# Differential attention plus gated linear attention with input and output projections

A Trainium2 kernel in Tile, and a series of changes to it. Each change is traced through the code, then its result is given.

The input projection splits each matrix into blocks and forms seven products per column pair, each operand held as a high and a low float32r part. `sp` prefetches weight blocks into the four-slot `raw` tag, `act` and `dve` turn them into `ring` tiles, and pinned PE matmuls accumulate in PSUM banks taken from the `free` list. `step` combines the products and sends the projected blocks to DRAM scratch, while `go` interleaves the `gla` generators and `wo_step`, which prepares the output weights. Attention then runs `scores`, `turn` and `weigh`, and the output projection sums mixed tiles against `wo`. Tile supplies semaphores and slots, and `keep_in_program_order` and `issue_after` add explicit order.

## The inputs

The reference program's inputs, by name, type and shape:

~~~text
x: float32 [1, 1024, 1024]
pre_norm_g: float32 [1, 1024]
post_norm_g: float32 [1, 1024]
w_in: float32 [1, 1024, 7184]
w_gk_up: float32 [1, 16, 512]
b_gk: float32 [1, 512]
lambda_q1: float32 [1, 64]
lambda_k1: float32 [1, 64]
lambda_q2: float32 [1, 64]
lambda_k2: float32 [1, 64]
attn_subln_g: float32 [1, 128]
gla_norm_g: float32 [1, 256]
w_out: float32 [1, 2048, 1024]
~~~

## The kernel

This version passes the check below. Parts that the changes do not touch are left out, as marked.

~~~python
from contextlib import ExitStack, nullcontext
import concourse.bass as bass
import concourse.tile as tile
from concourse import mybir
from concourse.masks import make_identity
from concourse._compat import with_exitstack
F32 = mybir.dt.float32
F32R = mybir.dt.float32r
AF = mybir.ActivationFunctionType
ALU = mybir.AluOpType
PSUM = bass.MemoryType.PSUM
P = 128
S = 1024
D = 1024
NT = S // P
KT = D // P
HB = 4
DA_HEADS = 8
GLA_HEADS = 4
EPS = 1e-6
BIG = 1e30
LAM_INIT = 0.2
QA, KA, VA, GA, QB, KB, VB, GB, GKL = 0, 1024, 2048, 3072, 4096, 4608, 5120, 6144, 7168
GK_RANK = 16
QSCALE = 128.0 ** -0.5
# ... lines 26 to 43 left out
):
    nc = tc.nc
    act, dve, pool, pe, sp = nc.scalar, nc.vector, nc.gpsimd, nc.tensor, nc.sync
    def fp(t):
        return t.bitcast(F32)
    def cols(half):
        return slice(half * 512, half * 512 + 512)
    const = ctx.enter_context(tc.tile_pool(name="const", bufs=1))
    pre_g = const.tile([P, KT], F32, name="pre_g")
    ident = const.tile([P, P], F32, name="ident")
    make_identity(nc, ident)
    eps_t = const.tile([P, 1], F32, name="eps_t")
    pool.memset(eps_t, EPS)
    ones = const.tile([P, P], F32R, name="ones")
    pool.memset(fp(ones), 1.0)
    NZ = 512
    maskt = const.tile([P, NZ + P], F32, name="maskt")
# ... lines 61 to 65 left out
    dsteps = [const.tile([P, NT], F32, name=f"dstep{g}") for g in range(GLA_HEADS)]
    bgk = const.tile([P, GLA_HEADS], F32, name="bgk")
    sub_g = const.tile([P, 1], F32, name="sub_g")
    gla_g = const.tile([P, 2], F32, name="gla_g")
    lam = const.tile([P, 1], F32, name="lam")
    lams = const.tile([P, 2], F32, name="lams")
# ... lines 72 to 84 left out
    psum = ctx.enter_context(tc.tile_pool(name="psum", bufs=1, space=PSUM))
    def bank(i, shape, name):
        return psum.tile(shape, F32, tag=f"b{i}", name=name)
    free = list(range(8))
    def take_bank(shape, name):
        i = free.pop(0)
        return bank(i, shape, name), i
    def mm(*a, **k):
        tc.keep_in_program_order(pe.matmul(*a, **k))
    def tr(dst, src):
        tc.keep_in_program_order(pe.transpose(dst, src, ident))
    edge = ctx.enter_context(tc.tile_pool(name="edge", bufs=1, side="right"))
    pool.memset(edge.tile([P, 120], F32, name="edge"), 0.0)
    hw = ctx.enter_context(tc.tile_pool(name="hw", bufs=1, side="right", reuse_waits="tile"))
    hpool_cm = tc.tile_pool(name="hpool", bufs=1, side="right")
    hpool = hpool_cm.__enter__()
    H = {}
    def block(n):
        if n not in H:
            pool_h, pieces = (hpool, 1) if n in ("s3", "s4") else (hw, 2)
            H[n] = [
                [
                    pool_h.tile(
# ... lines 108 to 114 left out
    def at(part, j):
        per = HB // len(part)
        return part[j // per][:, j % per]
    for n in ("h11", "h12"):
        block(n)
    kp = ctx.enter_context(tc.tile_pool(name="kp", bufs=1))
    ap_cm = tc.tile_pool(name="ap", bufs=1)
    ap = ap_cm.__enter__()
    def t2k(tag, bufs, name, dt=F32, shape=(P, 512)):
        return ap.tile(list(shape), dt, tag=tag, name=name, bufs=bufs)
    def t_c(name, dt=F32):
        return t2k("c", 4, name, dt)
    def t_st(name, dt=F32):
        return t2k("st", 4, name, dt)
# ... lines 129 to 133 left out
    for h in (0, 4):
        pairs += [("VA", h, VA + h * P), ("VA", h + 2, VA + h * P + 256)]
        pairs += [(n, h + 2, c + h * P + 256) for n, c in (("KA", KA), ("QA", QA)) if not h]
        pairs += [(n, 4, c + 512) for n, c in (("KA", KA), ("QA", QA)) if h]
    pairs += [("GA", g, GA + g * P) for g in range(0, DA_HEADS, 2)]
    pairs += [("KA", 6, KA + 768), ("QA", 6, QA + 768)]
    def wide(p):
        return pairs[p][0] in ("VA", "VB")
    raws = {}
    def load_raw(p, halves=(0, 1)):
        if p >= len(pairs):
            return
        c0 = pairs[p][2]
        for kh in halves:
            if kh not in raws.setdefault(p, {}):
                r = ap.tile([P, HB, 256], F32, tag="raw", name="w_raw", bufs=4)
                rows = slice(kh * 512, kh * 512 + 512)
                sp.dma_start(r, w_in[0, rows, c0 : c0 + 256].rearrange("(k p) c -> p k c", p=P))
                raws[p][kh] = r
    EARLY = 5
    order = [(0, 1), (1, 1), (0, 2), (1, 2), (2, 1), (3, 1), (2, 2), (3, 2), (4, 1), (4, 2)]
    n_early = len(order)
    y, z = len(pairs) - 2, len(pairs) - 1
    groups = []
    for p in range(y):
        if wide(p) and p % 2:
            groups[-1].append(p)
        else:
            groups.append([p])
    for prev, group in zip([[]] + groups, groups):
        for n in (1, 2, 5, 6, 4, 7):
            if (group[0], n) not in order[:n_early]:
                order += [(p, n) for p in group]
            if n == (7 - len(group) if group[0] < EARLY else 2):
                order += [(p, 3) for p in prev]
    i = order.index((1, 4))
    order[i : i + 2] = order[i + 1], order[i]
    order += [(y, 1), (y, 2), (y - 1, 3), (y, 5), (z, 1), (z, 2), (z, 5), (y, 6), (z, 6), (y, 4)]
    order += [(y, 7), (z, 4), (z, 7), (y, 3), (z, 3)]
    LEAD = 8
    ws, ws_wide, early = {}, {}, {}
    def load_early(p):
        c0 = pairs[p][2]
        if wide(p):
            early[p] = [kp.tile([P, HB, 256], F32, tag=f"ks{i}", name="w_early") for i in range(2)]
        else:
            r = kp.tile([P, 2, HB, P], F32, tag="ks0", name="w_early")
            early[p] = [r[:, 0], r[:, 1]]
        for kh, r in enumerate(early[p]):
            rows = slice(kh * 512, kh * 512 + 512)
            n = 256 if wide(p) else P
            sp.dma_start(r, w_in[0, rows, c0 : c0 + n].rearrange("(k p) c -> p k c", p=P))
    def prepare(i):
        if i >= len(order) or i in ws:
            return
        if i < 4:
            act_ins, dve_ins = normed[0][:2]
            with tc.issue_after(act_ins.ins), tc.issue_after(dve_ins.ins):
                make_weights(i)
        else:
            make_weights(i)
    def fetch_raw(p, n, i):
        if not wide(p):
            load_raw(p)
            if i >= n_early:
                load_raw(p + 1)
        elif p >= 4 or p == 0:
            load_raw(p)
            if p and n == 1:
                load_raw(p + 1)
            if n == 4:
                load_raw(p + 2, (0,))
                if p == 0:
                    load_raw(3, (0,))
            elif n == 7:
                if p == 0:
                    load_raw(3, (1,))
                else:
                    load_raw(p + 2, (1,))
        else:
            if n == 5:
                load_raw(2, (1,))
            elif n == 4:
                load_raw(4, (0,))
            elif n == 7:
                load_raw(4, (1,))
    def make_weights(i):
        p, n = order[i]
        if wide(p) and p % 2:
            ws[i] = ws_wide[p - 1, n]
            return
        if p in early and n < 3:
            src = early[p][n - 1]
        else:
            fetch_raw(p, n, i)
            if wide(p):
                (b11, b21), (b12, b22) = ([raws[q].get(kh) for kh in range(2)] for q in (p, p + 1))
            else:
                top, bot = raws[p][0], raws[p][1]
                b11, b12 = top[:, :, :P], top[:, :, P:]
                b21, b22 = bot[:, :, :P], bot[:, :, P:]
            def sub(dst, a, b):
                dve.tensor_tensor(dst, a, b, ALU.subtract)
                return dst
            if n == 5:
                src = sub(b11, b12, b11)
            elif n == 6:
                src = sub(b11, b22, b11)
            elif n == 4:
                src = sub(b21, b21, b11)
            elif n == 7:
                src = sub(b12, b22, b12)
            else:
                src = {1: b11, 2: b21, 3: b22}[n]
        if wide(p):
            w = [ap.tile([P, HB, 256], F32R, tag="ring", name="w", bufs=NRING) for _ in range(2)]
            ws_wide[p, n] = w
        else:
            w2 = ap.tile([P, 2, HB, P], F32R, tag="ring", name="w", bufs=NRING)
            w = [w2[:, 0], w2[:, 1]]
        act.copy(w[0], src)
        dve.tensor_tensor(w[1], src, fp(w[0]), ALU.subtract)
        ws[i] = w
    LEFT = {1: "h11", 2: "h12", 3: "s4", 4: "h22", 5: "s1", 6: "s2", 7: "s3"}
    NRING = 5
    def multiply(i, ps, start):
        p, n = order[i]
        hi, lo = H[LEFT[n]]
        w = ws.pop(i)
        if not wide(p):
            for j, (a, b) in enumerate(((0, hi), (1, hi), (0, lo))):
                for k in range(HB):
                    mm(
                        ps, w[a][:, k, :], at(b, k),
                        start=(start and j == 0 and k == 0), stop=(j == 2 and k == HB - 1),
                        skip_group_check=not start,
                    )
            return
        for j, (a, b) in enumerate(((0, hi), (1, hi), (0, lo))):
            for k in range(HB):
                for t in range(2):
                    c = (p % 2 * 2 + t) * P
                    mm(
                        ps[:, t * 256 : t * 256 + 256], at(b, k)[:, c : c + P], w[a][:, k, :],
                        start=(start and j == 0 and k == 0 and t == 0),
                        stop=(j == 2 and k == HB - 1), skip_group_check=True,
                    )
    decs = {}
    def take(kind, n, half, unit, c):
        cs = cols(half)
        if kind in ("QA", "KA"):
            h = n + unit
            ending = made[0] > len(order) - LEAD
            if ending and order[made[0] - 1][1] == 7:
                raw = ap.tile([P, 2, 512], F32R, tag="raw", name="qk_st", bufs=4)
                hi, lo = raw[:, 0], raw[:, 1]
            else:
                hi, lo = t_st("qk_hi", F32R), c.bitcast(F32R)
            scale = -0.125 if kind == "QA" else 1.0
            act.activation(hi, c, AF.Copy, scale=scale)
            dve.scalar_tensor_tensor(lo, c, scale, fp(hi), ALU.mult, ALU.subtract)
            d = qk_d["q" if kind == "QA" else "k"][h]
            for t, src in enumerate((hi, lo)):
                for m in range(2):
                    ins = sp.dma_start(d[m, t, :, cs], fp(src)[64 * m : 64 * m + 64])
                    if ending:
                        tc.keep_in_program_order(ins)
        elif kind in ("GA", "GB"):
            g = t_st("g")
            act.activation(g, c, AF.Exp, scale=-1.0)
            act.activation(g, g, AF.Ln, bias=1.0)
            act.activation(g, g, AF.Exp, scale=-1.0)
            dve.tensor_tensor(c, c, g, ALU.mult)
            d = g_d[n + unit] if kind == "GA" else gg_d[n][unit]
            sp.dma_start(d[:, cs], c)
        elif kind == "QB":
            g = n + unit
            e_q, _ = decs[g]
            qd = t_st("gqd")
            dve.scalar_tensor_tensor(c, c, QSCALE, e_q[:, cs], ALU.mult, ALU.mult)
            dve.tensor_tensor(
                qd.rearrange("p (n i) -> p n i", i=P),
                c.rearrange("p (n i) -> p n i", i=P),
                dsteps[g][:, half * 4 : half * 4 + 4].unsqueeze(2).to_broadcast([P, 4, P]),
                ALU.mult,
            )
            for t, src in enumerate((c, qd)):
                sp.dma_start(gq_d[g][t, :, cs], src)
        else:
            g = n + unit
            dve.tensor_tensor(c, c, decs[g][1][:, cs], ALU.mult)
            sp.dma_start(gq_d[g][2, :, cs], c)
    def take_values(p, half, unit, p0, p1):
        kind, n, _ = pairs[p - p % 2]
        tiles = slice(half * 4 + p % 2 * 2, half * 4 + p % 2 * 2 + 2)
        p0, p1 = (t.rearrange("p (n u c) -> p u n c", u=2, c=P) for t in (p0, p1))
        if kind == "VB":
            st = t_st("gv_st").rearrange("p (u n c) -> p u n c", u=2, c=P)
            dve.tensor_tensor(st, p0, p1, ALU.add)
            for u in range(2):
                sp.dma_start(gv_d[n + unit][u, :, tiles, :], st[:, u])
        else:
            c, hi = t_c("c"), t_st("v_hi", F32R)
            c, hi, lo = (
                t.rearrange("p (u n c) -> p u n c", u=2, c=P) for t in (c, hi, c.bitcast(F32R))
            )
            dve.tensor_tensor(c, p0, p1, ALU.add)
            act.copy(hi, c)
            dve.tensor_tensor(lo, c, fp(hi), ALU.subtract)
            for t, src in enumerate((hi, lo)):
                for u in range(2):
                    sp.dma_start(v_d[n + 2 * unit + u][t, :, tiles, :], fp(src[:, u]))
    sums = {}
    def step(i):
        p, n = order[i]
        kind, m, _ = pairs[p]
        def snap(k, ps):
            other = k == "s3" and (wide(p) or p >= len(pairs) - 2)
            b[k] = t_c("s") if other else t2k("s", 4, "s")
            act.copy(b[k], ps)
        b = sums.setdefault(p, {})
        name = {1: "x", 2: "y", 5: "z", 6: "x", 4: "y", 7: "x", 3: "z"}[n]
        if n in (1, 2, 4, 5):
            b[name], b["i" + name] = take_bank([P, 512], name)
        ps = b[name]
        multiply(i, ps, n not in (6, 7, 3))
        def done(half, unit, p0, p1):
            if wide(p):
                return take_values(p, half, unit, p0, p1)
            c = t_c("c")
            dve.tensor_tensor(c, p0, p1, ALU.add)
            take(kind, m, half, unit, c)
        if n == 1:
            snap("s1", ps)
        elif n == 2:
            done(0, 0, ps, b["s1"])
            free.append(b["iy"])
        elif n == 6:
            snap("s2", ps)
        elif n == 7:
            snap("s3", ps)
            free.append(b["ix"])
            done(1, 1, b["z"], b["s3"])
            done(1, 0, b["y"], b["s3"])
            free.append(b["iy"])
        elif n == 3:
            done(0, 1, ps, b["s2"])
            free.append(b["iz"])
    dec_n = [0]
    def t_dec(name):
        dec_n[0] += 1
        return kp.tile([P, S], F32, tag=("k0", "k1", "q0", "q1")[dec_n[0] % 4], name=name)
    xs, x2 = [], []
    def load_x(st):
        if st < 4:
            if st % 2 == 0:
                tag = ("s3_hi0", "s3_lo0")[st // 2]
                x2.append(hpool.tile([P, 2, D], F32, tag=tag, name="x2"))
            xt = x2[-1][:, st % 2, :]
        else:
            xt = t_dec("xt")
        sp.dma_start(xt, x[0, st * P : (st + 1) * P, :])
        xs.append(xt)
    def scale_x(st, cs, engine=pool):
        x_cs = xs[st][:, cs]
        return engine.tensor_scalar(x_cs, x_cs, norms[st], 1.0, ALU.mult, ALU.mult)
    norms, normed = {}, []
    def norm_x(*sts):
        n = len(sts)
        ssq = const.tile([P, 4, n], F32, tag=f"ssq{sts[0]}", name="ssq", bufs=1)
        for i, st in enumerate(sts):
            junk = hw.tile([P, D], F32, tag=("s2_hi0", "s2_lo0")[st % 2], name="junk")
            ins = act.activation(
                junk, xs[st], AF.Square, scale=D**-0.5, accum_out=ssq[:, 0, i : i + 1]
            )
            if n == 1:
                tc.keep_in_program_order(ins)
        pin = tc.keep_in_program_order if n == 1 else None
        normed[:] = [rstd(nc, ssq[:, :, :n], ssq[:, 0, :n], eps_t, pin)]
        for i, st in enumerate(sts):
# ... lines 414 to 431 left out
    def put(ps, k, dst, j):
        hi, lo = dst
        act.activation(at(hi, j), ps, AF.Copy, scale=pre_g[:, k : k + 1])
        dve.scalar_tensor_tensor(
            at(lo, j), ps, pre_g[:, k : k + 1], fp(at(hi, j)), ALU.mult, ALU.subtract
        )
    f1 = [hpool.tile([P, HB, 512], F32, tag=f"s4_{n}0", name=f"f1{n}") for n in ("hi", "lo")]
    def first(h):
# ... lines 440 to 445 left out
        for j in range(HB):
            put(ps[j][0], h * HB + j, (hi, lo), j)
            if h:
                act.activation(f1[h][:, j], ps[j][0], AF.Copy, scale=pre_g[:, h * HB + j : h * HB + j + 1])
            else:
                pool.tensor_tensor(f1[h][:, j], fp(at(hi, j)), fp(at(lo, j)), ALU.add)
            free.append(ps[j][1])
    def parts(n, j, f):
        hi, lo = block(n)
        act.copy(at(hi, j), f)
        dve.tensor_tensor(at(lo, j), f, fp(at(hi, j)), ALU.subtract)
    def blocks(j):
        pss = []
        for k in (j, j + HB):
            ps, i = take_bank([P, 512], "xT")
            for n in range(4):
                tr(ps[:, n * P : (n + 1) * P], xs[4 + n][:, k * P : (k + 1) * P])
            pss.append(ps)
            free.append(i)
        k = j + HB
        h21 = t_c("h21")
        act.activation(h21, pss[0], AF.Copy, scale=pre_g[:, j : j + 1])
        put(pss[1], k, block("h22"), j)
        s1 = t_c("s1")
        dve.scalar_tensor_tensor(s1, pss[1], pre_g[:, k : k + 1], h21, ALU.mult, ALU.add)
        parts("s1", j, s1)
        h11 = f1[0][:, j]
        dve.tensor_tensor(h21, h11, h21, ALU.subtract)
        dve.tensor_tensor(h11, s1, h11, ALU.subtract)
        parts("s2", j, h11)
        parts("s3", j, h21)
    made = [0]
    fill = []
    wo_todo = [(e % 16, dh) for e in range(8, 24) for dh in range(2)]
    wo_open = []
    def wo_step(n):
        if n in (1, 6) and wo_open:
            e, dh, raw = wo_open.pop()
            hi = t_c("wo_hi", F32R)
            act.copy(hi, raw)
            lo = raw.bitcast(F32R)
            dve.tensor_tensor(lo, raw, fp(hi), ALU.subtract)
            for t, src in enumerate((hi, lo)):
                sp.dma_start(wod[e][t][:, cols(dh)], fp(src))
        if n in (2, 4) and wo_todo:
            e, dh = wo_todo.pop(0)
            raw = ap.tile([P, 512], F32, tag="t4", name="wo_raw", bufs=1)
            sp.dma_start(raw, w_out[0, e * P : (e + 1) * P, cols(dh)])
            wo_open.append((e, dh, raw))
    def go(n):
        for _ in range(n):
            i = made[0]
            if i == len(order):
                return
            made[0] = i + 1
            for a in range(4):
                prepare(i + a)
            step(i)
            if order[i][0] > EARLY and not (wide(order[i][0]) and order[i][0] % 2):
                wo_step(order[i][1])
            if fill and next(fill[0], 0) == 0:
                fill.pop(0)
    prepare(0)
# ... lines 509 to 521 left out
    s4 = [kp.tile([P, 2, 512], F32, tag=f"k{i}", name="s4") for i in range(2)]
    for j in range(HB):
        dve.tensor_tensor(s4[j // 2][:, j % 2], f1[1][:, j], f1[0][:, j], ALU.subtract)
    for j in range(HB):
        parts("s4", j, s4[j // 2][:, j % 2])
    gkl = kp.tile([P, S], F32R, tag="ks0", name="gkl")
    ku = kp.tile([P, 2, 512], F32R, tag="ks1", name="ku")
    up, keep = ku[:, 0], fp(ku)[:, 1]
    def low_rank():
        R = GK_RANK
        pool.memset(keep, 1.0)
        pool.memset(keep.rearrange("p (c i) -> p c i", i=64)[:, :, 0:1], 0.0)
        gk_up = t_c("gk_up")[:R]
        sp.dma_start(gk_up, w_gk_up[0])
        wl2 = kp.tile([P, KT + HB, 64], F32R, tag="q0", name="wl2")
# ... lines 537 to 572 left out
    def decay(g):
# ... lines 574 to 589 left out
        last = const.tile([P, NT, 2], F32, tag="last", name="last", bufs=2)
# ... lines 591 to 626 left out
    def gla_loads(g, half):
        if g < GLA_HEADS and (g, half) not in loaded:
            cs = cols(half)
            kq = kp.tile([P, 2, 512], F32, tag="q0", name="kq")
            v = kp.tile([P, 2, 4, P], F32, tag="k0", name="gv")
            qd = kp.tile([P, 512], F32, tag="q1", name="gqd")
# ... lines 633 to 639 left out
    def gla(g):
        u = None
        for half in range(2):
            cs = cols(half)
            kq, v, qd = gla_loads(g, half)
            gates = kp.tile([P, 2, 512], F32, tag="ks1", name="gg")
            yield
            o = kp.tile([P, 2, 512], F32, tag="ks0", name="go")
            an = kp.tile([P, 2, 4, P], F32, tag="k1", name="gan")
            a, kn = an[:, 0], an[:, 1]
            pa, ib = take_bank([P, 4, P], "pa")
            for i in range(4):
                c = slice(i * P, i * P + P)
                mm(pa[:, i, :], kq[:, 0, c], kq[:, 1, c], start=True, stop=True)
            free.append(ib)
            act.copy(a, pa)
            pool.affine_select(
                a, a, [[0, 4], [1, P]], ALU.is_ge, 0.0, base=0, channel_multiplier=-1
            )
            pk, ib = take_bank([P, 4, P], "pk")
            for i in range(4):
                tr(pk[:, i, :], kq[:, 0, i * P : i * P + P])
            free.append(ib)
            act.copy(kn, pk)
            for t in range(2):
                sp.dma_start(gates[:, t], gg_d[g][t, :, cs])
# ... lines 666 to 669 left out
            for m in range(2):
                kv, ib = take_bank([P, 2, 256], "kv")
                n = half * 4 + 2 * m
                for i in range(min(2, NT - 1 - n)):
                    for t in range(2):
                        mm(
                            kv[:, i, t * P : (t + 1) * P], kn[:, 2 * m + i, :],
                            v[:, t, 2 * m + i, :], start=True, stop=True,
                        )
                for i in range(min(2, NT - 1 - n)):
                    u1, u = u, ap.tile([P, 256], F32, tag="gu", name="gu", bufs=5)
                    if u1 is None:
                        dve.tensor_copy(u, kv[:, i])
                    else:
                        dve.scalar_tensor_tensor(
                            u, u1, dsteps[g][:, n + i : n + i + 1], kv[:, i], ALU.mult, ALU.add
                        )
                    us.append(u)
                free.append(ib)
            yield
            yield
            for m in range(2):
                po, ib = take_bank([P, 2, 256], "gpo")
                for i in range(2):
                    c = slice((2 * m + i) * P, (2 * m + i + 1) * P)
                    for t in range(2):
                        oc = po[:, t, i * P : (i + 1) * P]
                        mm(
                            oc, v[:, t, 2 * m + i, :], a[:, 2 * m + i, :],
                            start=True, stop=(us[2 * m + i] is None),
                        )
                        if us[2 * m + i] is not None:
                            u_t = us[2 * m + i][:, t * P : (t + 1) * P]
                            mm(oc, u_t, qd[:, c], start=False, stop=True)
                act.copy(o[:, :, m * 256 : m * 256 + 256], po)
                free.append(ib)
            yield
            gla_loads(*((g, 1) if half == 0 else (g + 1, 0)))
            sqs = kp.tile([P, 2, 512], F32, tag="k1", name="sqs")
            for t in range(2):
                act.activation(sqs[:, t], o[:, t], AF.Square)
            sq = t_c("sq")
            dve.tensor_tensor(sq, sqs[:, 0], sqs[:, 1], ALU.add)
            hl = kp.tile([P, 2, 512], F32R, tag="k1", name="sq_hl")
            act.copy(hl[:, 0], sq)
            dve.tensor_tensor(hl[:, 1], sq, fp(hl[:, 0]), ALU.subtract)
            yield
            yield
            yield
            ms, ib = take_bank([P, 512], "gms")
            for i in range(2):
                mm(ms, ones, hl[:, i], start=(i == 0), stop=(i == 1))
            r = t_c("r")
            act.activation(r, ms, AF.Ln, bias=eps_t, scale=1.0 / 256)
# ... lines 724 to 726 left out
            for t in range(2):
# ... lines 728 to 734 left out
                for i, src in enumerate((m_hi[:, t], m_lo)):
                    sp.dma_start(
                        mixe[half * 4 : half * 4 + 4, i, :, 2 * g + t, :].rearrange("s p c -> p s c"),
                        fp(src).rearrange("p (s c) -> p s c", c=P),
                    )
            yield
    def chain(*streams):
        for st in streams:
            yield from st
    def load_qk(h, n, half):
        if h % 2 and half == 0 and n != "q":
            t = smps[0].tile([P, 2, 512], F32R, tag=f"{n}0", name=f"{n}0")
        else:
            t = kp.tile([P, 2, 512], F32R, tag=f"{n}{half}", name=f"{n}{half}")
        for m in range(2):
            d = qk_d["q" if n == "q" else "k"][h][m, :, :, cols(half)]
            if n != "ks":
                ins = sp.dma_start(fp(t[:, m]), d.rearrange("t p s -> (t p) s"))
            else:
                for i in range(2):
                    ins = sp.dma_start(fp(t[64 * i : 64 * i + 64, m]), d[1 - i])
        qk_load[:] = [ins.ins]
        qk[h, n, half] = t
    qk, smps, qk_load = {}, [], []
    go(order.index((12, 5)) - made[0])
    fill.append(chain(*(gla(g) for g in range(GLA_HEADS))))
    go(len(order) - made[0] - LEAD)
    for _ in fill[0] if fill else ():
        pass
# ... lines 764 to 768 left out
    load_qk(0, "q", 0)
    E, wo = D // P, {}
    md = mixd.rearrange("(e p) s -> p e s", p=P)
    def weights(e):
        i = e % 8
        wo[e] = [
            hw.tile(
                [P, D], F32R, tag=f"{('h11', 'h12', 's1', 'h22')[i // 2]}_{n}{i % 2}", name=f"wo_{n}"
            )
            for n in ("hi", "lo")
        ]
        for t in range(2):
            ins = sp.dma_start(fp(wo[e][t]), wod[e][t])
            if E + 6 <= e < 2 * E:
                tc.keep_in_program_order(ins)
    n_mix = [0]
    def mix_tiles():
        n_mix[0] += 1
        return [
            hw.tile([P, 8, P], F32R, tag=f"s2_{n}{n_mix[0] % 2}", name=f"m_{n}")
            for n in ("hi", "lo")
        ]
    def mix(st):
        part = mix_tiles()
        for t in range(2):
            ins = sp.dma_start(fp(part[t]), mixe[st, t])
            if st < 2:
                tc.keep_in_program_order(ins)
        return part
    for e in range(E, E + 6):
# ... lines 799 to 804 left out
    go(3)
    assert not wo_todo and not wo_open
    ap_cm.__exit__(None, None, None)
    hpool_cm.__exit__(None, None, None)
    order_b = list(free)
    assert len(order_b) == 8
    SC, TR, PO, Y = order_b[:3], order_b[3:5], order_b[5], order_b[6:]
    def merge(*streams):
        now = [st[0] for st in streams]
        live = [iter(st[3]) for st in streams]
        until = [None] * len(streams)
        while any(live):
            ready = [i for i, it in enumerate(live) if it and (until[i] is None or until[i]())]
            i = min(ready, key=lambda i: now[i])
            now[i] = max(now[i], min(now[k] for k in ready))
            c = next(live[i], None)
            until[i] = None
            if c is None:
                live[i] = None
            elif callable(c):
                until[i] = c
            else:
                begin, end, cost, _ = streams[i]
                now[i] += c * (end - begin) / cost
    smp_cm = tc.tile_pool(name="sm", bufs=1, reuse_waits="tile")
    smp = smp_cm.__enter__()
    smps.append(smp)
    pp = ctx.enter_context(tc.tile_pool(name="pp", bufs=1, side="right", reuse_waits="tile"))
    stored, last_mix = [], {}
    def pin(first, ins):
        if first:
            tc.keep_in_program_order(ins)
    def parts_of(n):
        return [(0, max(n, 256))] if n <= 512 else [(0, 512), (512, max(n, 768))]
    def load_v(h):
        v = [smp.tile([P, NT, P], F32R, tag="v", name=f"v{t}", bufs=4) for t in range(2)]
        for t in range(2):
            with tc.issue_after(qk_load[0]) if h else nullcontext():
                ins = sp.dma_start(fp(v[t]), v_d[h][t])
            if h == 0:
                tc.keep_in_program_order(ins)
        return v
    v_first = load_v(0)
    n_sc, n_tr = [0], [0]
    def sc_bank(name, shape):
        n_sc[0] += 1
        return bank(SC[n_sc[0] % 3], shape, name)
    def tr_bank(name, shape):
        n_tr[0] += 1
        return bank(TR[n_tr[0] % 2], shape, name)
    w, used, scored, opened = {}, set(), [], {}
    def scores(h, qb):
        n = (qb + 1) * P
        qc = slice(qb % 4 * P, qb % 4 * P + P)
        st = const.tile([P, 6], F32, tag="stt", name="stt", bufs=4)
        p0 = pp.tile([P, n], F32, tag=f"p0_{qb}", name="p0", bufs=1 + (qb > 5))
        p1 = smp.tile([P, S], F32, tag="p1", name="p1", bufs=2)
        for m, p in enumerate((p0, p1)):
            q = qk[h, "q", qb // 4][:, m, qc]
            parts = parts_of(n)
            if h == DA_HEADS - 1 and (qb, m) in ((1, 1), (0, 0), (0, 1)):
                parts = [(0, 512)]
            for i, (a, b) in enumerate(parts):
                sc = sc_bank("sc", [P, 512])
                for j, name in enumerate(("k", "ks")):
                    for half in range(2):
                        lo, hi = max(a, half * 512), min(b, half * 512 + 512)
                        if lo < hi:
                            mm(
                                sc[:, lo - a : hi - a], q,
                                qk[h, name, half][:, m, lo - half * 512 : hi - half * 512],
                                start=(j == 0), stop=(j == 1),
                            )
                e = min(b, n)
                last = i == len(parts) - 1
                behind = tc.issue_after(lowest[0]) if (h, qb) == (0, NT - 2) else nullcontext()
                with behind:
# ... lines 882 to 922 left out
    def blocks_of(kt, half):
        return range(max(kt - 4 * half, 0), 4)
    def turn(h, half, kts):
        pt = tr_bank("wtr", [P, 512])
        n = 0
        for kt in kts:
            for i in blocks_of(kt, half):
                tr(pt[:, n : n + P], w[h, 4 * half + i][:, kt * P : (kt + 1) * P])
                n += P
        hi = smp.tile([P, 512], F32R, tag="wt_hi", name="wt_hi", bufs=3)
        lo = smp.tile([P, 512], F32R, tag="wt_lo", name="wt_lo", bufs=3)
        act.copy(hi[:, :n], pt[:, :n])
        dve.tensor_tensor(lo[:, :n], pt[:, :n], fp(hi[:, :n]), ALU.subtract)
        return hi, lo
    def weigh(po, half, kts, v, wt):
        hi, lo = wt
        n = 0
        for kt in kts:
            ns = len(blocks_of(kt, half)) * P
            for i, (a, b) in enumerate(((v[0], hi), (v[1], hi), (v[0], lo))):
                mm(
                    po[:, 512 - ns :], a[:, kt, :], b[:, n : n + ns],
                    start=(kt == 0 and i == 0), stop=(kt >= 4 * half and i == 2),
                    skip_group_check=True,
                )
            n += ns
    def attn_norm(h, half, o):
        if h < DA_HEADS - 1:
            gate = smp.tile([P, 512], F32, tag="gate", name="gate", bufs=2)
        else:
            gate = kp.tile([P, 512], F32, tag=("q1", "k1")[half], name="gate")
        with tc.issue_after(qk_load[0]):
            sp.dma_start(gate, g_d[h][:, cols(half)])
        sq = smp.tile([P, 512], F32, tag="r", name="sq", bufs=1)
        hl = smp.tile([P, 512], F32R, tag="sq_hl", name="sq_hl", bufs=1)
        fold = smp.tile([P, 512], F32, tag="fold", name="fold", bufs=1)
# ... lines 959 to 972 left out
        r = smp.tile([P, 512], F32, tag="r", name="r", bufs=1)
# ... lines 974 to 984 left out
    def all_values():
        AHEAD = 2
# ... lines 987 to 992 left out
        def norm_step():
            while norms_todo:
                c = next(norms_todo[0], None)
                if c is not None:
                    return
                norms_todo.pop(0)
        for i, (h, half, kts) in enumerate(units):
# ... lines 1000 to 1010 left out
            if kts == (0,):
                o = smp.tile([P, 512], F32, tag="o", name="o", bufs=3)
# ... lines 1013 to 1031 left out
    wop = ctx.enter_context(tc.tile_pool(name="wop", bufs=1, side="right", reuse_waits="tile"))
    mix_load = []
    def load_mix(st, e, n, pool_d=None):
        rows = slice(st * P, (st + 1) * P)
        if pool_d:
            raw = pool_d.tile([P, 4, P], F32, tag="m_raw", name="m_raw", bufs=4)
        else:
            raw = wop.tile([P, 4, P], F32, tag="m_raw", name="m_raw", bufs=4)
        mix_load[:] = [sp.dma_start(raw[:, :n, :], md[:, e : e + n, rows]).ins]
        return raw
    def mix_part(st, e, n, raw=None, pool_d=None):
        raw = load_mix(st, e, n, pool_d) if raw is None else raw
        if pool_d:
            hi, lo = (
                pool_d.tile([P, 4, P], F32R, tag=f"m_{p}", name=f"m_{p}", bufs=4) for p in ("hi", "lo")
            )
        else:
            hi, lo = mix_tiles()
        pin(pool_d, act.copy(hi[:, :n, :], raw[:, :n, :]))
        dve.tensor_tensor(lo[:, :n, :], raw[:, :n, :], fp(hi[:, :n, :]), ALU.subtract)
        return hi, lo
    def last_part(st, part):
        src = last_mix[st // 4][:, st % 4 * P : st % 4 * P + P]
        hi, lo = part
        pin(True, act.copy(hi[:, 3, :], src))
        dve.tensor_tensor(lo[:, 3, :], src, fp(hi[:, 3, :]), ALU.subtract)
    def times(ps, part, e0, dh, e, last):
        mh, ml = part
        hi, lo = wo[e]
        for i, (a, b) in enumerate(((mh, hi), (ml, hi), (mh, lo))):
            mm(
                ps, a[:, e - e0, :], b[:, cols(dh)],
                start=(e == e0 and i == 0), stop=(e == last and i == 2),
            )
    def y_bank(st, dh, name):
        return bank(Y[dh], [P, 512], name)
    def y_tile(ps):
        y = smp.tile([P, 512], F32, tag="yst", name="yst", bufs=2)
        act.copy(y, ps)
        return y
# ... lines 1072 to 1141 left out
    def sums_of(n):
        if n not in sums_so_far:
            yp = sums_so_far[n] = kp.tile([P, 2, 512], F32, tag=("k0", "ks0", "q0")[n], name="yp")
            for dh in range(2):
                sp.dma_start(yp[:, dh], yd[ENDS[n]][dh])
        return sums_so_far[n]
    def mix_pair(n):
        hi, lo = (t.rearrange("p (a b) c -> p a b c", b=4) for t in mix_tiles())
        for i, st in enumerate(ENDS[n : n + 2]):
            raw = load_mix(st, 4, 3)
            act.copy(hi[:, i, :3], raw[:, :3])
            dve.tensor_tensor(lo[:, i, :3], raw[:, :3], fp(hi[:, i, :3]), ALU.subtract)
            parts_d[st] = hi[:, i], lo[:, i]
    def early_ends():
        for e in range(4, 7):
            last_times(ENDS[2], 0, parts_d[ENDS[2]], e)
        for st in ENDS[:2]:
            last_part(st, parts_d[st])
            for dh in range(2):
                last_times(st, dh, parts_d[st], 7)
        seed(ENDS[2], 1, PO, sums_of(2)[:, 1])
        for st in ENDS[2:4]:
            last_part(st, parts_d[st])
    parts_d, ps_d = {}, {}
    opened.update(dict.fromkeys(Y))
    LAST, ENDS = 2, [4, 5, 6, 7, 0, 1, 2, 3]
    def open_bank(b):
        if b not in opened:
            opened[b] = bank(b, [P, 512], "yps")
            mm(opened[b], ones, wo[4][0][:, :512], start=True, stop=True)
    def seed(st, dh, b, yp):
        open_bank(b)
        ps = ps_d[st, dh] = opened.pop(b, None) or bank(b, [P, 512], "yps")
        opened[b] = None
        pin(b not in Y, act.copy(ps, yp))
    def last_times(st, dh, part, e):
        mh, ml = part
        hi, lo = wo[e]
        for i, (a, b) in enumerate(((mh, hi), (ml, hi), (mh, lo))):
            mm(
                ps_d[st, dh], a[:, e - 4, :], b[:, cols(dh)],
                start=False, stop=(e == 7 and i == 2), skip_group_check=True,
            )
    T = 8 * 36.0
    LAG, SOON = 34.0, 2.0
# ... lines 1187 to 1196 left out
    fin = ctx.enter_context(tc.tile_pool(name="fin", bufs=3, reuse_waits="tile"))
    post_g = fin.tile([P, D], F32, name="post_g", bufs=1)
# ... lines 1199 to 1201 left out
    def fetch(n):
# ... lines 1203 to 1207 left out
        if n > 2:
            yps[n] = [fin.tile([P, 512], F32, name="yp", bufs=6) for _ in range(2)]
            for dh in range(2):
                sp.dma_start(yps[n][dh], yd[st][dh])
        if n >= NT - LAST:
            xts[n] = fin.tile([P, D], F32, name="xt", bufs=2)
            sp.dma_start(xts[n], x[0, st * P : st * P + P, :])
    def prime(n):
        if n < 3 or n >= NT:
            return
        st = ENDS[n]
        if n > 3:
            parts_d[st] = mix_part(st, 4, 3, raws_d[n], fin)
            last_part(st, parts_d[st])
        for dh in range(2):
            seed(st, dh, banks[(2 * n + dh) % 8], yps[n][dh])
    def finish(n):
        st = ENDS[n]
        rows = slice(st * P, (st + 1) * P)
        y = fin.tile([P, D], F32, name="y")
        ssq = const.tile([P, 4, 1], F32, tag="end_ssq", name="ssq", bufs=3)
        for dh in range(2):
            for e in range((8, 8, 7 - 3 * dh)[n] if n < 3 else 4, 8):
                last_times(st, dh, parts_d[st], e)
            junk = fin.tile([P, 512], F32, name="junk", bufs=2)
# ... lines 1233 to 1257 left out
    for n in range(NT):
        prime(n + 2)
        fetch(n + 4)
        finish(n)
def rstd(nc, t, s, eps, pin=None):
    pin = pin or (lambda ins: ins)
    pin(nc.scalar.activation(t[:, 1], s, AF.Ln, bias=eps))
# ... lines 1265 to 1277 left out
_INS = [
# ... lines 1279 to 1281 left out
_TC = {"schedule_with_timeline_sim": True}
_OUTS = [((1, 1024, 1024), "float32")]
def kernel(**inputs):
# ... lines 1285 to 1291 left out
    for name in _INS:
        a = _np.ascontiguousarray(inputs[name])
        arrays[f"in_{name}_dram"] = a
        args.append(nc.dram_tensor(f"in_{name}_dram", a.shape, _mybir.dt.from_np(a.dtype), kind="ExternalInput").ap())
    for i, (shape, dtype) in enumerate(_OUTS):
        dt = _mybir.dt.from_np(_np.dtype(dtype))
        args.append(nc.dram_tensor(f"out_{i}_dram", shape, dt, kind="ExternalOutput").ap())
# ... lines 1299 to 1304 left out
~~~

## The check

Each version is built for the chip and then run in the instruction-level simulator with its race detector on. The run must end, and the outputs must be finite and agree with the reference within bounds. A version can fail by a data race (a PSUM bank conflict among them), a semaphore race, a deadlock, NaN or inf, wrong values, a read of memory that it has not written, or a refusal by the build. The simulator fills memory that was never written with NaN and refuses most reads of bytes that still belong to an earlier tile. Tile gives a tile its slot at its first write; tiles of one tag take their slots in the order in which the code first writes them, while other ready work may be reordered; a deadlock over slots is found when the kernel is built.

## Change 1, to the kernel above

~~~diff
--- before.py
+++ after.py
@@ -777,9 +777,10 @@
             )
             for n in ("hi", "lo")
         ]
+        engine = sp if e < E else pool
         for t in range(2):
-            ins = sp.dma_start(fp(wo[e][t]), wod[e][t])
-            if E + 6 <= e < 2 * E:
+            ins = engine.dma_start(fp(wo[e][t]), wod[e][t])
+            if e >= E:
                 tc.keep_in_program_order(ins)
     n_mix = [0]
     def mix_tiles():
@@ -835,7 +836,7 @@
         if first:
             tc.keep_in_program_order(ins)
     def parts_of(n):
-        return [(0, max(n, 256))] if n <= 512 else [(0, 512), (512, max(n, 768))]
+        return [(0, n)] if n <= 512 else [(0, 512), (512, n)]
     def load_v(h):
         v = [smp.tile([P, NT, P], F32R, tag="v", name=f"v{t}", bufs=4) for t in range(2)]
         for t in range(2):
~~~

The change issues the `wo` loads for `e >= E` from the `pool` queue, all kept in program order, and makes `parts_of` return widths that end at `n`. Two things are to be checked: whether each pinned load in `weights` can get its `hw` slot and `wod` data without waiting on work held behind it, and whether every `sc` column read after `scores` is written by its matmuls.

For e = 8 to 13, `weights` writes `h11_*`, `h12_*` and `s1_*` slots, and through `LEFT` products 1, 2 and 5 read those blocks. `go(len(order) - made[0] - LEAD)` leaves eight steps, `(y, 6)` to `(z, 3)`, holding products 6, 4, 7 and 3 only, so all those readers stand earlier in the code. In `order` an entry opened at product 2 or 4 closes at the next 1 or 6. After `(z, 6)` nothing closes, so `assert not wo_todo and not wo_open` allows no opening in the last eight steps. `wod[8]` to `wod[13]`, first in `wo_todo`, are stored before the loop. Each newly pinned load waits on earlier code only; e = 14 and 15 were pinned already.

For n <= 512 the part `(0, n)` that `parts_of` returns lies in half 0 and its matmuls write `sc[:, 0:n]`. For n > 512 the part `(512, n)` lies in half 1 and they write `sc[:, 0:n - 512]`. Both j passes cover the same range. `e = min(b, n)` keeps its value; the dropped columns lay past it.

Verdict: it passes the check.

Result: the version passed the check.

## Change 2, to the kernel above

~~~diff
--- before.py
+++ after.py
@@ -671,11 +671,10 @@
                 kv, ib = take_bank([P, 2, 256], "kv")
                 n = half * 4 + 2 * m
                 for i in range(min(2, NT - 1 - n)):
-                    for t in range(2):
-                        mm(
-                            kv[:, i, t * P : (t + 1) * P], kn[:, 2 * m + i, :],
-                            v[:, t, 2 * m + i, :], start=True, stop=True,
-                        )
+                    mm(
+                        kv[:, i].rearrange("p (t c) -> p t c", c=P), kn[:, 2 * m + i, :],
+                        v[:, :, 2 * m + i, :], start=True, stop=True,
+                    )
                 for i in range(min(2, NT - 1 - n)):
                     u1, u = u, ap.tile([P, 256], F32, tag="gu", name="gu", bufs=5)
                     if u1 is None:
~~~

The change replaces the two `kv` matmuls per chunk, one for each `t`, with one matmul over 256 columns through three-dimensional views of `kv` and `v`. Two things are to be checked: whether `v[:, :, 2 * m + i, :]` and the rearranged `kv[:, i]` walk `t` and `c` in the same order, and whether `kv[:, 0]` keeps its values when the `i = 1` matmul starts in that bank.

`v` has shape `[P, 2, 4, P]`, so `v[:, :, 2 * m + i, :]` is `[P, 2, P]`: t outside, c inside, 256 moving columns. `kv[:, i]` has 256 columns, and `"p (t c) -> p t c"` with `c=P` puts element (t, c) at column t * 128 + c. That is the column that `t * P : (t + 1) * P` gave it. The stationary operand `kn[:, 2 * m + i, :]` is the same for both t, so every output column gets the same product, and 256 columns stay under the limit of 512.

The `kv` tile is `[P, 2, 256]` fp32, 2 KiB per partition, one bank. Both matmuls carry `start=True`. The Trainium skill's page "PSUM — Partial Sum Buffer" states that such a matmul clears the written-bits of the bank and leaves its data. `kv[:, 0]` is complete after its single matmul and no later matmul adds to it, so its 256 values remain when i = 1 writes columns 256 to 511. The copy loop uses the same `range(min(2, NT - 1 - n))`, so with n = 6 only `kv[:, 0]` is written and only it is read.

Verdict: it passes the check.

Result: the version passed the check.

## Change 3, to the kernel above

~~~diff
--- before.py
+++ after.py
@@ -195,19 +195,17 @@
     def fetch_raw(p, n, i):
         if not wide(p):
             load_raw(p)
-            if i >= n_early:
+            if i >= n_early and n > 1:
                 load_raw(p + 1)
         elif p >= 4 or p == 0:
             load_raw(p)
             if p and n == 1:
                 load_raw(p + 1)
-            if n == 4:
+            if n == 7:
                 load_raw(p + 2, (0,))
+            elif n == 4:
                 if p == 0:
-                    load_raw(3, (0,))
-            elif n == 7:
-                if p == 0:
-                    load_raw(3, (1,))
+                    load_raw(3)
                 else:
                     load_raw(p + 2, (1,))
         else:
~~~

The change reorders the prefetches in `fetch_raw`: a narrow pair loads its successor only from `n > 1`, and the halves loaded at `n == 4` and `n == 7` change. Two things are to be checked: whether each `raw` tile's slot among four is released by work that need not follow that load, and whether every `raws[p][kh]` that `make_weights` reads has been loaded by then.

In `make_weights`, product 4 reads `b11` and `b21` last, 7 reads `b12` last and 3 reads `b22` last; a narrow pair's top half ends at 7 and its bottom at 3. At `(p, 2)` a narrow pair after pair 4 asks for two tiles while three slots hold its own halves and the previous pair's bottom. The first takes the fourth slot; the second waits for the previous pair's product 3, next in `order`. Pair 4 asks at `(4, 5)`; its second tile waits for `(2, 3)`, which stands behind `(4, 6)`, and that product reads pair 4's own blocks. A later wide pair's load of pair p + 1 at `(p, 1)` is unchanged; its second tile waits for `(p - 1, 3)`, which `order` puts before `(p, 5)`. At product 4 such a pair asks for `raws[p + 2][1]`, and at 7 for `raws[p + 2][0]`; product 4 frees two slots for them. For pair 0, `load_raw(3)` takes the two slots of product 4, `load_raw(2, (0,))` that of 7, and `raws[2][1]` that of `(0, 3)`. No releasing product reads the tile being loaded.

`(2, 5)` reads `raws[2][0]` and `raws[3][0]`, and `(2, 6)` reads `raws[3][1]`, all requested by pair 0. `(2, 4)` reads `raws[2][1]`, requested at `(2, 5)`. Past the early entries of `order`, pair p + 2 starts after both calls of its wide predecessor, and a narrow pair's successor starts after that pair's request.

Verdict: it passes the check.

Result: the version passed the check.

## Change 4, on top of change 3

~~~diff
--- before.py
+++ after.py
@@ -160,16 +160,13 @@
             groups[-1].append(p)
         else:
             groups.append([p])
-    for prev, group in zip([[]] + groups, groups):
-        for n in (1, 2, 5, 6, 4, 7):
-            if (group[0], n) not in order[:n_early]:
-                order += [(p, n) for p in group]
-            if n == (7 - len(group) if group[0] < EARLY else 2):
-                order += [(p, 3) for p in prev]
-    i = order.index((1, 4))
-    order[i : i + 2] = order[i + 1], order[i]
-    order += [(y, 1), (y, 2), (y - 1, 3), (y, 5), (z, 1), (z, 2), (z, 5), (y, 6), (z, 6), (y, 4)]
-    order += [(y, 7), (z, 4), (z, 7), (y, 3), (z, 3)]
+    for group, after in zip(groups, groups[1:] + [[]]):
+        for n in (1, 2, 5, 6, 7, 4, 3):
+            order += [(p, n) for p in group if (p, n) not in order]
+            if n == 7 and len(group) == 1 and after:
+                order += [(p, 1) for p in after[:1]]
+    order += [(y, 1), (y, 2), (y, 5), (z, 1), (z, 2), (z, 5), (y, 6), (z, 6), (y, 7)]
+    order += [(z, 7), (y, 4), (z, 4), (y, 3), (z, 3)]
     LEAD = 8
     ws, ws_wide, early = {}, {}, {}
     def load_early(p):
@@ -211,9 +208,9 @@
         else:
             if n == 5:
                 load_raw(2, (1,))
+            elif n == 7:
+                load_raw(4, (0,))
             elif n == 4:
-                load_raw(4, (0,))
-            elif n == 7:
                 load_raw(4, (1,))
     def make_weights(i):
         p, n = order[i]
@@ -277,19 +274,19 @@
                         stop=(j == 2 and k == HB - 1), skip_group_check=True,
                     )
     decs = {}
-    def take(kind, n, half, unit, c):
+    def take(kind, n, half, unit, src, c):
         cs = cols(half)
         if kind in ("QA", "KA"):
             h = n + unit
             ending = made[0] > len(order) - LEAD
-            if ending and order[made[0] - 1][1] == 7:
+            if ending and order[made[0] - 1][1] in (7, 4):
                 raw = ap.tile([P, 2, 512], F32R, tag="raw", name="qk_st", bufs=4)
                 hi, lo = raw[:, 0], raw[:, 1]
             else:
                 hi, lo = t_st("qk_hi", F32R), c.bitcast(F32R)
             scale = -0.125 if kind == "QA" else 1.0
-            act.activation(hi, c, AF.Copy, scale=scale)
-            dve.scalar_tensor_tensor(lo, c, scale, fp(hi), ALU.mult, ALU.subtract)
+            act.activation(hi, src, AF.Copy, scale=scale)
+            dve.scalar_tensor_tensor(lo, src, scale, fp(hi), ALU.mult, ALU.subtract)
             d = qk_d["q" if kind == "QA" else "k"][h]
             for t, src in enumerate((hi, lo)):
                 for m in range(2):
@@ -298,17 +295,17 @@
                         tc.keep_in_program_order(ins)
         elif kind in ("GA", "GB"):
             g = t_st("g")
-            act.activation(g, c, AF.Exp, scale=-1.0)
+            act.activation(g, src, AF.Exp, scale=-1.0)
             act.activation(g, g, AF.Ln, bias=1.0)
             act.activation(g, g, AF.Exp, scale=-1.0)
-            dve.tensor_tensor(c, c, g, ALU.mult)
+            dve.tensor_tensor(c, src, g, ALU.mult)
             d = g_d[n + unit] if kind == "GA" else gg_d[n][unit]
             sp.dma_start(d[:, cs], c)
         elif kind == "QB":
             g = n + unit
             e_q, _ = decs[g]
             qd = t_st("gqd")
-            dve.scalar_tensor_tensor(c, c, QSCALE, e_q[:, cs], ALU.mult, ALU.mult)
+            dve.scalar_tensor_tensor(c, src, QSCALE, e_q[:, cs], ALU.mult, ALU.mult)
             dve.tensor_tensor(
                 qd.rearrange("p (n i) -> p n i", i=P),
                 c.rearrange("p (n i) -> p n i", i=P),
@@ -319,15 +316,20 @@
                 sp.dma_start(gq_d[g][t, :, cs], src)
         else:
             g = n + unit
-            dve.tensor_tensor(c, c, decs[g][1][:, cs], ALU.mult)
+            dve.tensor_tensor(c, src, decs[g][1][:, cs], ALU.mult)
             sp.dma_start(gq_d[g][2, :, cs], c)
-    def take_values(p, half, unit, p0, p1):
+    def take_values(p, half, unit, p0, p1=None):
         kind, n, _ = pairs[p - p % 2]
         tiles = slice(half * 4 + p % 2 * 2, half * 4 + p % 2 * 2 + 2)
-        p0, p1 = (t.rearrange("p (n u c) -> p u n c", u=2, c=P) for t in (p0, p1))
+        p0, p1 = (
+            t if t is None else t.rearrange("p (n u c) -> p u n c", u=2, c=P) for t in (p0, p1)
+        )
         if kind == "VB":
             st = t_st("gv_st").rearrange("p (u n c) -> p u n c", u=2, c=P)
-            dve.tensor_tensor(st, p0, p1, ALU.add)
+            if p1 is None:
+                act.copy(st, p0)
+            else:
+                dve.tensor_tensor(st, p0, p1, ALU.add)
             for u in range(2):
                 sp.dma_start(gv_d[n + unit][u, :, tiles, :], st[:, u])
         else:
@@ -335,9 +337,11 @@
             c, hi, lo = (
                 t.rearrange("p (u n c) -> p u n c", u=2, c=P) for t in (c, hi, c.bitcast(F32R))
             )
-            dve.tensor_tensor(c, p0, p1, ALU.add)
-            act.copy(hi, c)
-            dve.tensor_tensor(lo, c, fp(hi), ALU.subtract)
+            if p1 is not None:
+                dve.tensor_tensor(c, p0, p1, ALU.add)
+                p0 = c
+            act.copy(hi, p0)
+            dve.tensor_tensor(lo, p0, fp(hi), ALU.subtract)
             for t, src in enumerate((hi, lo)):
                 for u in range(2):
                     sp.dma_start(v_d[n + 2 * unit + u][t, :, tiles, :], fp(src[:, u]))
@@ -350,17 +354,19 @@
             b[k] = t_c("s") if other else t2k("s", 4, "s")
             act.copy(b[k], ps)
         b = sums.setdefault(p, {})
-        name = {1: "x", 2: "y", 5: "z", 6: "x", 4: "y", 7: "x", 3: "z"}[n]
-        if n in (1, 2, 4, 5):
+        name = {1: "x", 2: "y", 5: "z", 6: "x", 4: "x", 7: "x", 3: "z"}[n]
+        if n in (1, 2, 5):
             b[name], b["i" + name] = take_bank([P, 512], name)
         ps = b[name]
-        multiply(i, ps, n not in (6, 7, 3))
-        def done(half, unit, p0, p1):
+        multiply(i, ps, n in (1, 2, 5))
+        def done(half, unit, p0, p1=None):
             if wide(p):
                 return take_values(p, half, unit, p0, p1)
             c = t_c("c")
-            dve.tensor_tensor(c, p0, p1, ALU.add)
-            take(kind, m, half, unit, c)
+            if p1 is not None:
+                dve.tensor_tensor(c, p0, p1, ALU.add)
+                p0 = c
+            take(kind, m, half, unit, p0, c)
         if n == 1:
             snap("s1", ps)
         elif n == 2:
@@ -370,10 +376,10 @@
             snap("s2", ps)
         elif n == 7:
             snap("s3", ps)
+            done(1, 1, b["z"], b["s3"])
+        elif n == 4:
+            done(1, 0, ps)
             free.append(b["ix"])
-            done(1, 1, b["z"], b["s3"])
-            done(1, 0, b["y"], b["s3"])
-            free.append(b["iy"])
         elif n == 3:
             done(0, 1, ps, b["s2"])
             free.append(b["iz"])
~~~

The change reorders the products, starts the next pair's first product before a narrow pair's fourth, and accumulates product 4 into bank `x`. Two things are to be checked: whether `wo_step` under the new `order` reads each `wo_raw` before the next needs the single `t4` slot, given tag `c`'s write order, and whether `x` holds the whole sum when `done(1, 0, ps)` reads it.

For narrow neighbours past `EARLY` and before pair `y`, `order` runs `(p, 2)`, `(p, 5)`, `(p, 6)`, `(p, 7)`, `(p + 1, 1)`, `(p, 4)`, `(p, 3)`, `(p + 1, 2)`. `wo_step` opens at 2 and 4 and closes at 1 and 6. The entry of `(p, 2)` closes at `(p, 6)`, and for the first such p `(p + 1, 1)` finds `wo_open` empty. `(p, 4)` opens B, and `(p + 1, 2)` opens C with no close between. `wo_open.pop()` takes the newest, so `(p + 1, 6)` closes C, and product 1 of the next group, after `(p + 1, 7)`, closes B.

`wo_raw` has tag `t4` with `bufs=1`. C's load waits for B's slot, which B frees only after its `act.copy(hi, raw)`, its subtraction and its store. B's `wo_hi` has tag `c`, and C's `wo_hi` of that tag is written earlier in the code. B's copy therefore waits for C's copy, C's copy for C's load, and C's load for B's slot. The circle is closed.

Bank `x` starts at product 1; 6, 7 and 4 pass `start` False and add. It is freed after `done(1, 0, ps)`, so that place holds.

Verdict: it deadlocks.

Result: the version deadlocked.

~~~text
DeadlockException: Deadlock detected!
Tile wo_raw_1984 (needed by I-1985, InstDMACopy from kernel.py::497) is waiting for a slot of tag 't4' of pool 'ap' (bufs=1); all of that tag's slots are held by wo_raw_1938.
Tile w_2141 (needed by I-2142, InstTensorCopy from kernel.py::249) is waiting for a slot of tag 'ring' of pool 'ap' (bufs=5); all of that tag's slots are held by w_2025, w_2050, w_2074, w_2095, w_2115.
Tile w_raw_2230 (needed by I-2231, InstDMACopy from kernel.py::151) is waiting for a slot of tag 'raw' of pool 'ap' (bufs=4); all of that tag's slots are held by w_raw_1896, w_raw_2046, w_raw_2048, w_raw_2228.
If the tiles on a line above must be live at the same time, raise bufs= for their tag or give some of them another tag.
  line 1303, in kernel: with _tile.TileContext(nc, **_TC) as tc:
~~~
